# A change to a kernel

A Trainium2 kernel in Tile. Each change is traced through the code before it is run; then its result is given, and at the end why.

## The inputs

From the reference program:

~~~python
D_MODEL = 1024
BATCH = 1
SEQ = 512
DEPTH = 2
DEC_BATCH = 1
DEC_SEQ = 512
PAST_LEN = 128
N_MIXERS = 2
N_FGROUPS = 8
F_GROUP = D_MODEL // N_FGROUPS
HEAD_DIM = 128
N_HEADS = D_MODEL // HEAD_DIM
N_KV_HEADS = 2
KV_GROUP = N_HEADS // N_KV_HEADS
QKV_DIM = (N_HEADS + 2 * N_KV_HEADS) * HEAD_DIM
AXIS_DIM = HEAD_DIM // 2
ROPE_THETA = 10000.0
GRID_W = 64
Q_BLOCK = 128
D_FF = 4 * D_MODEL
EPS = 1e-6
kernel_name = "fourier_gqa_axial_hybrid_encoder"
_drawn_inputs = setup_inputs
def setup_inputs(seed: int = 0) -> dict:
    key = jax.random.key(seed)
    ks = jax.random.split(key, 16)
    n_a = (DEPTH + N_MIXERS - 1) // N_MIXERS
    n_b = DEPTH // N_MIXERS
    f32 = jnp.float32
    def w(k, shape, fan_in):
        return jax.random.normal(k, shape, f32) * (fan_in ** -0.5)
    def gain(k, shape):
        return 1.0 + 0.02 * jax.random.normal(k, shape, f32)
    return {
        "x_prompt": jax.random.normal(ks[0], (BATCH, SEQ, D_MODEL), f32),
        "x_sample": jax.random.normal(ks[1], (DEC_BATCH, DEC_SEQ, D_MODEL), f32),
        "fourier_norm": gain(ks[2], (n_a, D_MODEL)),
        "fourier_w_out": w(ks[3], (n_a, D_MODEL, D_MODEL), D_MODEL),
        "attn_norm": gain(ks[4], (n_b, D_MODEL)),
        "attn_w_qkv": w(ks[5], (n_b, D_MODEL, QKV_DIM), D_MODEL),
        "attn_q_norm": gain(ks[6], (n_b, HEAD_DIM)),
        "attn_k_norm": gain(ks[7], (n_b, HEAD_DIM)),
        "attn_w_o": w(ks[8], (n_b, N_HEADS * HEAD_DIM, D_MODEL), N_HEADS * HEAD_DIM),
        "mlp_norm": gain(ks[9], (DEPTH, D_MODEL)),
        "mlp_w_up": w(ks[10], (DEPTH, D_MODEL, D_FF), D_MODEL),
        "mlp_w_down": w(ks[11], (DEPTH, D_FF, D_MODEL), D_FF),
        "final_norm": gain(ks[12], (D_MODEL,)),
    }
def setup_inputs(seed=0):
    import zlib
    import numpy as np
    out = dict(_drawn_inputs(seed))
    spreads = {}
    factors = {'fourier_norm': 4.252,
     'attn_norm': 8.0,
     'attn_q_norm': 8.0,
     'attn_k_norm': 8.0,
     'final_norm': 2.895}
    for name, (base, spread) in spreads.items():
        noise = np.random.default_rng([zlib.crc32(name.encode()), seed]).standard_normal(out[name].shape)
        drawn = base * np.exp(spread * noise) if base else spread * noise
        out[name] = __import__('jax').numpy.asarray(drawn.astype(out[name].dtype))
    for name, factor in factors.items():
        out[name] = (out[name] * factor).astype(out[name].dtype)
    return out
~~~

## The kernel

This version passes the check below. Parts that the changes do not touch are left out, as marked.

~~~python
import math
from itertools import chain
from contextlib import nullcontext
import numpy as np
import concourse.bass as bass
import concourse.tile as tile
from concourse import mybir
from concourse._compat import with_exitstack
from concourse.masks import make_identity
F32 = mybir.dt.float32
F32R = mybir.dt.float32r
BF16 = mybir.dt.bfloat16
AF = mybir.ActivationFunctionType
ALU = mybir.AluOpType
AX = mybir.AxisListType
P = 128
D = 1024
S = 512
NSEQ = 2
NT = S // P
KC = D // P
DFF = 4096
NF = DFF // P
NH = 8
NKV = 2
HD = 128
EPS = 1e-6
GRID_W = 64
ROPE_THETA = 10000.0
NP = NF // 2
AHEAD = 8
PLAIN = 2
ROW, SUM = ("b11", "b21"), ("b22", "t1", "t2", "t3", "t4")
GROUPS = ((0, 4), (4, 4), (8, 4), (12, 4)), ((2, 4), (6, 4), (10, 2), (12, 4))
GROUPS4 = [(l, g) for l in range(2) for g in range(4) if GROUPS[l][g][1] == 4]
GROUP2, = [g for g in GROUPS[1] if g[1] == 2]
@with_exitstack
def trunk_kernel(ctx, tc, x_in, xt_in, y_out, dcos, dsin, feat, rope, gfour, gcol, grow, gfin,
# ... lines 39 to 41 left out
    cons = ctx.enter_context(tc.tile_pool(name="cons", bufs=1))
    rawp = ctx.enter_context(tc.tile_pool(name="rawp", bufs=5))
    wp = ctx.enter_context(tc.tile_pool(name="wp", bufs=4))
    act = ctx.enter_context(tc.tile_pool(name="act", bufs=38))
    tmp = ctx.enter_context(tc.tile_pool(name="tmp", bufs=8))
    sm = ctx.enter_context(tc.tile_pool(name="sm", bufs=24))
    psp = ctx.enter_context(tc.tile_pool(name="psp", bufs=8, space=bass.MemoryType.PSUM))
    drm = ctx.enter_context(tc.tile_pool(name="drm", bufs=1, space=bass.MemoryType.DRAM))
    n_ = [0]
    def nm(s):
        n_[0] += 1
        return f"{s}_{n_[0]}"
    def slot(shape, dt):
        return act.tile(shape, dt, tag="u4", name=nm("u"))
    def tm(shape=(P, 512), dt=F32):
        return tmp.tile(list(shape), dt, tag="t2", name=nm("t"))
    def small(n=4):
        return sm.tile([P, n], F32, tag="s", name=nm("s"), padded_shape=[P, 8])
    def ps():
        return psp.tile([P, 512], F32, tag="ps", name=nm("ps"))
    def f32(ap):
        return ap.bitcast(F32)
    def mm3(out, lh, ll, rh, rl, first, last):
        nc.tensor.matmul(out, lh, rh, start=first, stop=False)
        nc.tensor.matmul(out, lh, rl, start=False, stop=False)
        nc.tensor.matmul(out, ll, rh, start=False, stop=last)
    def split(dst_hi, dst_lo, src, eng=nc.vector):
        nc.scalar.copy(dst_hi, src)
        eng.tensor_sub(dst_lo, src, f32(dst_hi))
    def split_scaled(dst_hi, dst_lo, src, scale):
        nc.scalar.activation(dst_hi, src, AF.Copy, scale=scale)
        nc.vector.scalar_tensor_tensor(dst_lo, src, scale, f32(dst_hi), ALU.mult, ALU.subtract)
    def load_raw(src, shape=(P, 1024)):
        raw = rawp.tile(list(shape), F32, tag="raw", name=nm("raw"))
        nc.sync.dma_start(raw, src)
        return raw
    def own():
        w = wp.tile([P, 2, 1024], F32R, tag="w", name=nm("w"))
        return w[:, 0], w[:, 1]
    def narrow():
        w = slot([P, 2, 512], F32R)
        return w[:, 0], w[:, 1]
    def halves(raw, n=512, home=own):
        hi, lo = home()
        split(hi[:, : 2 * n], lo[:, : 2 * n], raw)
        return [(hi[:, i * n : (i + 1) * n], lo[:, i * n : (i + 1) * n]) for i in range(2)]
    def lent():
        return slot([P, 1024], F32R), slot([P, 1024], F32R)
    def load_w(src, eng=nc.vector, parts=1, home=own):
        raw = load_raw(src)
        w = home()
        for i in range(parts):
            sl = slice(i * 1024 // parts, (i + 1) * 1024 // parts)
            split(w[0][:, sl], w[1][:, sl], raw[:, sl], eng)
        return w
    def sumsq(xt, out):
        junk = tm((P, 1024), BF16)
        nc.scalar.activation(junk, xt, AF.Square, accum_out=out)
    def rsqrt(out, ss, n, inv, room=None):
        for step in rsqrt_steps(out, ss, n, inv, room=room):
            step()
    def rsqrt_steps(out, ss, n, inv, more=EPS, room=None):
        v, r = small(n)[:, :n], small(n)[:, :n]
        s, t = (small(n)[:, :n], small(n)[:, :n]) if room is None else (room[:, :n], room[:, n : 2 * n])
        return [
            lambda: nc.vector.tensor_scalar(v, ss, inv, more, ALU.mult, ALU.add),
            lambda: nc.scalar.activation(s, ss, AF.Sqrt, scale=inv, bias=eps[:, :1] if more is EPS else more),
            lambda: nc.vector.reciprocal(r, s),
            lambda: nc.vector.tensor_mul(t, r, r) if room is None else nc.scalar.activation(t, r, AF.Square),
            lambda: nc.vector.scalar_tensor_tensor(t, t, -0.5, v, ALU.mult, ALU.mult),
            lambda: nc.vector.scalar_tensor_tensor(out, t, 1.5, r, ALU.add, ALU.mult),
        ]
    xs, acc, apart = {}, {}, {}
    def load_xs(q, src):
        for i in range(4):
            xs[q, i] = slot([P, 2, 512], F32)
            nc.sync.dma_start(xs[q, i], src[i])
    def xt(q, fo):
        return xs[q, fo // 2][:, fo % 2]
    def square(q, fo, n=512, alone=False, first=0):
        if fo == first:
            acc[q] = tm()
        s = acc[q] if fo == first else tm()
        nc.scalar.activation(s[:, :n], xt(q, fo)[:, :n], AF.Square)
        if alone:
            apart[q] = s
        elif fo != first:
            nc.gpsimd.tensor_add(acc[q][:, :n], acc[q][:, :n], s[:, :n])
    def sums(q, n=NT):
        o = ps()
        parts = [acc[q]] + ([apart.pop(q)] if q in apart else [])
        for t in range(n):
            for i, x in enumerate(parts):
                nc.tensor.matmul(o[:, 2 * t : 2 * t + 2], x[:, t * P : (t + 1) * P], ones,
                                 start=i == 0, stop=i == len(parts) - 1)
        return o[:, 0 : 2 * n : 2], o[:, 64:]
    def spread(r, n=NT):
        o, rows = ps()[:, : n * P], tm()
        for t in range(n):
            nc.tensor.transpose(o[:, t * P : (t + 1) * P], r[:, t : t + 1].broadcast_to([P, P]), ident)
        nc.scalar.copy(rows[:, : n * P], o)
        return rows
    def make_h(q, fo, g0):
        h = slot([P, 2, 512], F32R)
        split_scaled(h[:, 0], h[:, 1], xt(q, fo), gc[:, g0 + fo : g0 + fo + 1])
        return h
    park = drm.tile([NSEQ, 4, P, 2, 512], F32, name="park")
    def put_away(q, i):
        nc.sync.dma_start(park[q, i], xs[q, i])
    class Blocks:
        def __init__(self, g0):
            self.g0, self.f, self.r, self.rows, self.b = g0, {}, {}, {}, {}
        def gain(self, q, fo):
            if (q, fo // 2) not in self.f:
                self.f[q, fo // 2] = slot([P, 2, 512], F32)
            nc.scalar.activation(self.f[q, fo // 2][:, fo % 2], xt(q, fo), AF.Copy,
                                 scale=gc[:, self.g0 + fo : self.g0 + fo + 1])
        def root(self, q):
            self.r[q] = small()
            ss, room = sums(q)
            rsqrt(self.r[q][:, :NT], ss, NT, 1.0 / D, room)
        def spread(self, q):
            self.rows[q] = spread(self.r[q])
        def norm(self, q, i):
            f = self.f[q, i]
            nc.vector.tensor_mul(f, f, self.rows[q].unsqueeze(1).broadcast_to([P, 2, 512]))
        def put(self, name, f):
            h = slot([P, 2, 512], F32R), slot([P, 2, 512], F32R)
            split(h[0], h[1], f)
            self.b.setdefault(name, []).append(h)
        def first(self, i):
            self.norm(0, i)
            h = slot([P, 2, 512], F32R), slot([P, 2, 512], F32R)
            nc.scalar.copy(h[0], self.f[0, i])
            self.b.setdefault("b11" if i < 2 else "b21", []).append(h)
        def first_lo(self, i):
            h = self.b["b11" if i < 2 else "b21"][i % 2]
            nc.vector.tensor_sub(h[1], self.f[0, i], f32(h[0]))
# ... lines 180 to 202 left out
        def operand(self, name):
            return [(h[0][:, i], h[1][:, i]) for h in self.b[name] for i in range(2)]
# ... lines 205 to 232 left out
    def load_x(q, t):
        xa[q, t] = slot([P, D], F32)
        nc.sync.dma_start(xa[q, t], x_in[q][t * P : (t + 1) * P, :])
    def table(src, n):
        raw = rawp.tile([P, n], F32, tag="raw", name=nm("raw"))
        nc.sync.dma_start(raw, src)
        return raw
    def w_pair(src, n, a):
        b = slot([P, D], F32)
        nc.sync.dma_start(a[:n], src[0])
        nc.sync.dma_start(b[:n], src[1])
        return a, b
    def begin():
        gr = slot([P, D], F32)
        nc.sync.dma_start(gr, gfour)
        load_x(0, 0)
        load_x(0, 1)
# ... lines 250 to 254 left out
        gc = cons.tile([P, 4 * KC], F32, name="gc")
# ... lines 256 to 260 left out
    eps = cons.tile([P, 1], F32, name="eps")
    nc.vector.memset(eps, EPS)
    mask = cons.tile([P, 1], F32, name="mask")
    nc.vector.memset(mask, 1.0)
    nc.vector.memset(mask[0:1, :], 0.0)
    ones = cons.tile([P, 2], F32, name="ones")
    nc.vector.memset(ones, 1.0)
    ident = cons.tile([P, P], F32, name="ident")
# ... lines 269 to 278 left out
    def table_cos_hi():
        for c in range(2):
            nc.scalar.copy(cosT[c][:, 0], rcos[:, c * 258 : (c + 1) * 258])
    def table_cos_lo(c):
        nc.vector.tensor_sub(cosT[c][:, 1], rcos[:, c * 258 : (c + 1) * 258], f32(cosT[c][:, 0]))
    def table_alt():
        nc.scalar.copy(altT, rcos[:, 516:774])
    def table_sin():
        split(sinT[:, 0], sinT[:, 1], rsin)
    def table_feat():
        split(ft[:, 0], ft[:, 1], rft[:, :256])
        nc.scalar.copy(nyqT, rft[:, 334:846])
        nc.scalar.copy(pickT, rft[:, 256:334])
    ee, oo, ny = {}, {}, {}
    class Front:
        def __init__(self, q, c):
            self.q, self.c = q, c
            self.ss, self.r = small(2), small(2)
            self.steps = rsqrt_steps(self.r[:, :2], self.ss[:, :2], 2, 1.0 / D)
            self.xg, self.p, self.m = [None] * 2, [None] * 2, [None] * 2
        def squares(self, i):
            sumsq(xa[self.q, 2 * self.c + i], self.ss[:, i : i + 1])
        def gain(self, i):
            self.xg[i] = slot([P, D], F32)
            nc.vector.tensor_mul(self.xg[i], xa[self.q, 2 * self.c + i], gr)
        def plus(self, i):
            self.p[i] = tm()
            nc.vector.tensor_add(self.p[i], self.xg[i][:, :512], self.xg[i][:, 512:])
        def plus_there(self, i):
            self.p[i] = self.xg[i][:, :512]
            nc.gpsimd.dma_start(self.p[i], self.xg[i][:, 512:], accum_op=ALU.add)
        def minus(self, i):
            self.m[i] = tm()
            nc.vector.tensor_sub(self.m[i], self.xg[i][:, :512], self.xg[i][:, 512:])
        def chain(self, a, b):
            for step in self.steps[a:b]:
                step()
            if b == 6 and self.c == 0:
                self.rm = small(1)
                nc.vector.tensor_mul(self.rm[:, :1], self.r[:, 1:2], mask)
        def scale(self, some=slice(0, 2)):
            for x in (self.m[0], self.p[0])[some]:
                nc.scalar.activation(x, x, AF.Copy, scale=self.r[:, 0:1])
        def combine(self):
            (p1, p2), (m1, m2), r, w = self.p, self.m, self.r, 8
            stt = nc.vector.scalar_tensor_tensor
            n32 = sm.tile([P, 16], F32, tag="n32", name=nm("n32"), bufs=2)
            n = sm.tile([P, 2, 16], F32R, tag="ny", name=nm("ny"), bufs=4)
# ... lines 327 to 335 left out
        def split_hi(self):
            h = [slot([P, 2, 512], F32R) for _ in range(2)]
            ee[self.q, self.c], oo[self.q, self.c] = h
            for x, y in zip(h, (self.p[0], self.m[1])):
                nc.scalar.copy(x[:, 0], y)
        def split_lo(self):
            for x, y in ((ee, self.p[0]), (oo, self.m[1])):
                x = x[self.q, self.c]
                nc.vector.tensor_sub(x[:, 1], y, f32(x[:, 0]))
        def split_even(self):
            e = slot([P, 2, 512], F32R)
            split(e[:, 0], e[:, 1], self.p[0])
            ee[self.q, self.c] = e
        def split_odd(self):
            o = slot([P, 2, 512], F32R)
            if self.c == 0:
                nc.scalar.activation(self.m[1][0:1, :], self.p[1][0:1, :], AF.Copy, scale=self.r[0:1, 1:2])
            split(o[:, 0], o[:, 1], self.m[1])
            oo[self.q, self.c] = o
        def split(self):
            self.split_even()
            self.split_odd()
    def seq_even(o, lhs, alt, c):
        if c == 1:
            nc.tensor.matmul(o, alt[0], altT, start=False, stop=False)
            nc.tensor.matmul(o, alt[1], altT, start=False, stop=False)
        mm3(o, lhs[0], lhs[1], cosT[c][:, 0], cosT[c][:, 1], c == 0, c == 1)
    def seq_nyq(q, c, o):
        seq_even(o[0:8, :258], [ny[q, c][:, i, 0:8] for i in range(2)],
                 [ny[q, 0][:, i, 8:16] for i in range(2)], c)
    def seq_part(q, j, c, o, v):
        js = slice(j * P, (j + 1) * P)
        seq_even(o[:, :258], [ee[q, c][:, i, js] for i in range(2)],
                 [oo[q, 0][:, i, js] for i in range(2)], c)
        cs = slice(c * 256, (c + 1) * 256)
        mm3(v[:, :256], oo[q, c][:, 0, js], oo[q, c][:, 1, js],
            sinT[:, 0, cs], sinT[:, 1, cs], c == 0, c == 1)
    def seq_evac(o, v):
        a, b = slot([P, 2, 258], F32R), tm((P, 2, 256), F32R)
        split(a[:, 0], a[:, 1], o[:, :258])
        split(b[:, 0], b[:, 1], v[:, :256])
        return a, b
# ... lines 378 to 392 left out
    def nyq_out(q, en):
        t = slot([P, 258], F32R)[0:72]
        nc.scalar.copy(t, en[0:72, :258])
        nc.vector.tensor_sub(t[64:72], en[64:72, :258], f32(t[64:72]))
        un[q] = t
# ... lines 398 to 400 left out
        on, ov = ps(), [(ps(), ps()) for _ in range(3)]
# ... lines 402 to 428 left out
    class Fold:
        def __init__(self, j):
            self.j = j
            a = rawp.tile([P, D], F32, tag="raw", name=nm("raw")) if j < 3 else slot([P, D], F32)
            self.a, self.b = w_pair(w_four[:, j], P, a)
        def minus(self):
            nc.vector.tensor_sub(self.b, self.a, self.b)
            nc.gpsimd.dma_start(self.a, w_four[1, self.j], accum_op=ALU.add)
        def odd(self):
            hi, lo = lent()
            split(hi, lo, self.b)
            wo.append((hi, lo))
        def even_hi(self):
            self.w = own()
            nc.scalar.copy(self.w[0], self.a)
        def even_lo(self):
            w = self.w
            nc.vector.tensor_sub(w[1], self.a, f32(w[0]))
            we[self.j] = w
    class FoldNyq:
        def __init__(self):
            self.w = slot([P, D], F32R)[0:72]
            nc.gpsimd.memset(f32(self.w), 0.0)
            self.d = drm.tile([2, 8, D], F32, name="nyq")
        def load(self):
            self.h = slot([P, 4, 64], F32R)
            nc.sync.dma_start(f32(self.h[:, 2:]), w_nyq)
        def combine(self):
            h, ab = self.h, f32(self.h[:, 2:])
            nc.vector.tensor_sub(ab[:, 0], ab[:, 0], ab[:, 1])
            nc.scalar.copy(h[:, 0], ab[:, 0])
            nc.vector.tensor_sub(h[:, 1], ab[:, 0], f32(h[:, 0]))
            nc.sync.dma_start(self.d.rearrange("i a (b f) -> (a b) i f", b=16), f32(h[:, :2]))
            for r, i in ((0, 0), (32, 1), (64, 0)):
                nc.sync.dma_start(f32(self.w[r : r + 8]), self.d[i])
    def outs(q, fos, ws, c0, n, extra=None):
        o = [ps()[:, :n] for _ in fos]
        def lhs(w, fo):
            return w[:, fo * P : (fo + 1) * P]
# ... lines 468 to 476 left out
    def even_outs(q, fos):
        return outs(q, fos, we, 0, 258, (wn.w, un[q]))
    def odd_outs(q, fos):
        return outs(q, fos, wo, 256, 256)
    def even_add(q, fo, o):
        x = xt(q, fo)
        nc.vector.tensor_add(x[:, :257], o[:, :257], x[:, :257])
        nc.vector.tensor_add(x[:, 257:], o[:, 1:256], x[:, 257:])
    def odd_add(q, fo, o):
        x = xt(q, fo)
        nc.vector.tensor_add(x[:, 1:256], o[:, 1:256], x[:, 1:256])
        nc.vector.tensor_sub(x[:, 257:], x[:, 257:], o[:, 1:256])
    def odd_put(q, fo, o):
        x = xt(q, fo)
        nc.scalar.copy(x[:, 1:256], o[:, 1:256])
        nc.scalar.activation(x[:, 257:], o[:, 1:256], AF.Copy, scale=-1.0)
    def even_put(q, fo, o):
        x = xt(q, fo)
        both = x.rearrange("p (h n) -> p h n", h=2)
        nc.vector.tensor_add(both[:, :, 1:], o[:, 1:256].unsqueeze(1).broadcast_to([P, 2, 255]), both[:, :, 1:])
        nc.scalar.copy(x[:, 0:257:256], o[:, 0:257:256])
    def add_input(q, i):
        nc.gpsimd.dma_start(xs[q, i], xt_in[q][i], accum_op=ALU.add)
    ET = mybir.EngineType
    with tc.manual_schedule(engines={ET.PE, ET.Activation, ET.DVE, ET.Pool, ET.SP}):
# ... lines 502 to 574 left out
        for fo in range(2):
# ... lines 576 to 578 left out
        for fo in range(2, 4):
# ... lines 580 to 582 left out
        for fo in range(4, 6):
# ... lines 584 to 590 left out
        for fo in range(6, 8):
            odd_put(0, fo, o[fo])
        def even(fo):
            even_put(0, fo, even_outs(0, [fo])[0])
            if fo % 2:
                add_input(0, fo // 2)
# ... lines 597 to 619 left out
        def hook1(at, j):
            if at == "seq":
                if j < 3:
                    square(0, j)
            else:
                square(0, 3 + j)
                if j == 3:
                    square(0, 7, alone=True)
        transform(1, hook=hook1)
        for fo in range(KC):
            e, = even_outs(1, [fo])
            even_add(1, fo, e)
            if fo < 4:
                for i in range(2 * fo, 2 * fo + 2):
                    blocks.gain(0, i)
                if fo != 2:
                    put_away(0, fo)
            if fo == 2:
                blocks.root(0)
# ... lines 639 to 645 left out
        def gain1(fo):
            blocks.gain(1, fo)
            if fo % 2:
                put_away(1, fo // 2)
        for fo in range(KC):
            odd_add(1, fo, odd_outs(1, [fo])[0])
            if fo == 7:
                rows.append(halves(raws[3]))
            if fo:
                square(1, fo - 1)
            if fo > 1:
                gain1(fo - 2)
# ... lines 658 to 661 left out
            if fo == 5:
                rows.append(halves(raws[2]))
        square(1, KC - 1, alone=True)
        for fo in range(KC - 2, KC):
            gain1(fo)
    def project(q, fo, ws, parts, n=512):
        o, fs, x = ps(), slice(fo * P, (fo + 1) * P), xt(q, fo)
        for k in range(len(parts)):
            w, a = ws[k], parts[k]
            mm3(o[:, :n], w[0][:, fs], w[1][:, fs], a[0][:, :n], a[1][:, :n], k == 0, k == len(parts) - 1)
        nc.vector.tensor_add(x[:, :n], o[:, :n], x[:, :n])
    spill = [{op: [drm.tile([n, P, 512], F32, name=f"spill_{l}_{op}_{g}") for g, (_, n) in enumerate(GROUPS[l])]
              for op in ROW + SUM} for l in range(2)]
    plain = [drm.tile([P, 2, 512], F32, name=f"plain_{f}") for f in range(2 * PLAIN)]
    def product(o, w, h, first=True):
        n = len(h)
        for k in range(n):
            sl = slice(k * P, (k + 1) * P)
            for i, (x, y) in enumerate(((0, 0), (0, 1), (1, 0))):
                nc.tensor.matmul(o, w[x][:, sl], h[k][y], start=first and k + i == 0,
                                 stop=k == n - 1 and i == 2, skip_group_check=not first)
    def first_product(l, blocks, rows, ahead):
        b = blocks.operand
        def put(op, p, src, queue):
            for g, (p0, n) in enumerate(GROUPS[l]):
                if p0 <= p < p0 + n:
                    (nc.scalar if op in ("b11", "b21", "b22") else queue).dma_start(spill[l][op][g][p - p0], src)
        def squares(t, src):
            nc.scalar.activation(t, src, AF.Relu)
            nc.scalar.activation(t, t, AF.Square)
        class Pair:
            def __init__(self, p):
                self.p, self.late = p, p >= AHEAD
            def load(self):
                self.raw = load_raw(w_up[l, 2 * self.p])
            def split_row(self):
                self.row = halves(self.raw)
            def first(self):
                self.t = slot([P, 2, 512], F32)
                self.o = ps()
                product(self.o, self.row[0], b("b11"))
                nc.scalar.copy(self.t[:, 0], self.o)
            def second(self):
                product(self.o, self.row[1], b("b21"), False)
                squares(self.t[:, 1], self.o)
            def load_sums(self):
                if self.p < AHEAD:
                    self.load()
                self.r1 = load_raw(w_up[l, 2 * self.p + 1])
            def sums_13(self):
                raw, r1 = self.raw, self.r1
                a11, a21, a22 = raw[:, :512], r1[:, :512], r1[:, 512:]
                self.s = rawp.tile([P, 1024], F32, tag="raw", name=nm("raw"))
                s = self.s
                nc.vector.tensor_sub(s[:, 512:], a11, a21)
                nc.vector.tensor_add(a21, a21, a22)
            def sum_2(self):
                nc.vector.tensor_sub(self.s[:, :512], self.r1[:, :512], self.raw[:, :512])
            def sum_4(self):
                self.x4 = tm()
                nc.vector.tensor_sub(self.x4, self.raw[:, 512:], self.s[:, :512])
            def split_23(self):
                self.s2, self.s3 = halves(self.s)
            def split_1(self):
                self.s1, self.a22 = halves(self.r1)
            def split_4(self):
                h = slot([P, 2, 512], F32R)
                self.s4 = h[:, 0], h[:, 1]
                split(*self.s4, self.x4)
            def rest(self, nxt, fill=iter(())):
# ... lines 732 to 734 left out
                nc.vector.tensor_add(u2, ob, t[:, 0])
                if nxt and nxt.late and not self.late:
                    nxt.split_row()
                product(oc, self.s3, b("t3"))
                nc.vector.tensor_add(u3, oc, u2)
                if self.late:
                    self.second()
                if nxt and self.p:
                    nxt.sums_13()
                if self.late and nxt:
                    nxt.split_row()
                next(fill, None)
                product(od, self.s1, b("t1"))
                nc.vector.tensor_add(u3, od, u3)
                squares(u3, u3)
                if nxt and not self.p:
                    nxt.sums_13()
                if nxt:
                    nxt.sum_2()
                    nxt.split_23()
                product(oc, self.a22, b("t4"), False)
                next(fill, None)
                v = tm()
# ... lines 758 to 768 left out
                return t[:, 1], t[:, 0], v, u3
            def out(self, b11, b12, b21, b22, eng=nc.gpsimd, queue=nc.sync):
                p = self.p
                if l and p < PLAIN:
                    for i, x in enumerate((b11, b12, b21, b22)):
                        nc.scalar.dma_start(plain[2 * p + i // 2][:, i % 2], x)
# ... lines 775 to 786 left out
        for p in range(AHEAD):
            if p == 4:
                blocks.spread(1)
            pair = pairs[p]
            if p < len(rows):
                pair.row = rows[p]
            else:
# ... lines 794 to 813 left out
        for _ in todo:
# ... lines 815 to 818 left out
        def early(ahead):
            pairs[-1].first()
            pairs[-1].second()
            pairs[-1].late = False
            for _ in range(3):
                yield next(ahead)
        for p, pair in enumerate(pairs[:-1]):
            if p >= AHEAD:
                pair.first()
            with tc.manual_schedule(engines={ET.DVE}) if p < AHEAD else nullcontext():
                done = pair.rest(pairs[p + 1], early(ahead) if p == NP - 2 else iter(()))
            if p + 2 < NP:
# ... lines 831 to 833 left out
            if p == NP - 3:
                next(ahead)
            pair.out(*done, queue=nc.sync if p < NP - 2 else nc.gpsimd)
        with tc.manual_schedule(engines={ET.DVE, ET.SP, ET.PE}):
            done = pairs[-1].rest(None, ahead)
        with tc.manual_schedule(engines={ET.SP}):
            for _ in ahead:
                pass
            pairs[-1].out(*done, nc.vector)
    def second_product(l, blocks, rows, late=lambda: None, ready=lambda m: None):
        e, new = [], [True] * 4
        there = set()
        def fetch(op, g, n):
            h = []
            for k in range(0, n, 2):
                hi, lo = slot([P, 2, 512], F32R), slot([P, 2, 512], F32R)
                nc.sync.dma_start(f32(lo), spill[l][op][g][k : k + 2].rearrange("n p f -> p n f"))
                h.append((hi, lo))
            return h
        def put(op, h):
            for hi, lo in h:
                split(hi, lo, f32(lo))
            b[op] = b.get(op, []) + [(hi[:, i], lo[:, i]) for hi, lo in h for i in range(2)]
        def add(x, o):
            nc.vector.tensor_add(x, o, x)
        def add_e(m, o):
            if new[m]:
                nc.scalar.copy(e[m], o)
            else:
                add(e[m], o)
            new[m] = False
        def residual(q, m):
            if (q, m) not in there:
                xs[q, m] = slot([P, 2, 512], F32)
                nc.sync.dma_start(xs[q, m], park[q, m])
                there.add((q, m))
            return xs[q, m]
        early, rows_early, there_later = {}, {}, []
        def row_raw(m, g, n):
            if (0, m, g) in early:
                return early[0, m, g]
            return load_raw(w_row4[GROUPS4.index((l, g)), m] if n == 4 else w_row2[m], (P, 2, n * P))
        def sums_raw(m, g, n):
            if (1, m, g) in early:
                return early[1, m, g]
            w = w_sum4[GROUPS4.index((l, g)), m] if n == 4 else w_sum2[m]
            s = rawp.tile([P, 2, n * P], F32, tag="raw", name=nm("raw"))
            nc.sync.dma_start(s[:, 1], w[:, 1])
            nc.gpsimd.dma_start(s[:, 1], w[:, 3], accum_op=ALU.add)
            return [s] + [load_raw(w[:, i : i + 2], (P, 2, n * P)) for i in (0, 2)]
        class Row:
            def __init__(self, m, g, n):
                self.m, self.g, self.n = m, g, n
            def load(self):
                residual(0, self.m)
                self.raw = None if self.m in rows_early else row_raw(self.m, self.g, self.n)
            def split(self):
                self.w = rows_early.pop(self.m, None) or halves(self.raw, self.n * P, (own, narrow)[self.n == 2])
            def first(self):
                self.o = ps()
                assert held["b11"] == self.g
                product(self.o, self.w[0], b["b11"])
                add_e(self.m, self.o)
            def second(self):
                assert held["b21"] == self.g
                product(self.o, self.w[1], b["b21"], False)
                add(xs[0, self.m][:, 0], self.o)
        class Sums:
            def __init__(self, m, g, n):
                self.m, self.g, self.n, self.o = m, g, n, {}
            def load(self):
                for q in range(NSEQ):
                    residual(q, self.m)
                self.s, self.x, self.y = sums_raw(self.m, self.g, self.n)
            def sum_23(self):
                a21, a11, a22 = self.x[:, 1], self.y[:, 0], self.y[:, 1]
                nc.vector.tensor_sub(a11, a11, a21)
                nc.vector.tensor_sub(self.s[:, 0], a22, a11)
            def split_12(self):
                self.s2, self.s1 = halves(self.s, self.n * P, (own, narrow)[self.n == 2])
            def sum_4(self):
                nc.vector.tensor_sub(self.x[:, 0], self.x[:, 0], self.s[:, 0])
            def split_4(self):
                hi, lo = (own, narrow)[self.n == 2]()
                self.s4 = hi[:, : self.n * P], lo[:, : self.n * P]
                split(*self.s4, self.x[:, 0])
            def split_3(self):
                self.s3, self.a22 = halves(self.y, self.n * P, (own, narrow)[self.n == 2])
            def go(self, i):
                m, x0, x1 = self.m, xs[0, self.m], xs[1, self.m]
                op, name, bank, dst = ((("s1", "t1", 5, x1[:, 1])), ("s3", "t3", 7, x1[:, 1]), ("s2", "t2", 6, None),
                                       ("s4", "b22", 5, x1[:, 0]), ("a22", "t4", 7, x0[:, 1]))[i]
                assert held[name] == self.g
                first = bank not in self.o
                if first:
                    self.o[bank] = ps()
                product(self.o[bank], getattr(self, op), b[name], first)
                if dst is None:
                    add_e(m, self.o[bank])
                else:
                    add(dst, self.o[bank])
        steps = [(16 * g + 4 * m if i else 16 * g - 8 + 4 * m if g else m - 4, i, m, g, n)
                 for i in range(2) for g, (_, n) in enumerate(GROUPS[l]) for m in range(4)]
        held = dict.fromkeys(ROW + SUM, 0)
        b, left = {}, [len(steps) // 4] * 4
        def ahead():
            h = fetch("b11", 0, 4)
# ... lines 941 to 945 left out
            raws.append(row_raw(1, 0, 4))
            h1 = fetch("t1", 0, 4)
            yield
            residual(0, 0)
            h3 = fetch("t3", 0, 4)
            yield
            put("b21", h)
            yield
            rows_early[0] = halves(raws[0], 4 * P)
            put("t1", h1)
            yield
            rows_early[1] = halves(raws[1], 4 * P)
            for m in range(2, 4):
                early[0, m, 0] = row_raw(m, 0, 4)
                residual(0, m - 1)
            there_later.append(("t3", h3))
            for op in ("t2", "b22", "t4"):
                there_later.append((op, fetch(op, 0, 4)))
                if op == "t2":
                    residual(0, 3)
                    early[1, 0, 0] = sums_raw(0, 0, 4)
            residual(1, 0)
        def finish(m):
            left[m] -= 1
            if left[m] == 0:
                nc.vector.tensor_add(xs[0, m][:, 1], xs[0, m][:, 1], e[m])
                nc.vector.tensor_add(xs[1, m], xs[1, m], e[m].unsqueeze(1).broadcast_to([P, 2, 512]))
                ready(m)
        first_product(l, blocks, rows, ahead)
        e += [tm() for _ in range(4)]
        items, waiting = [], []
        for _, i, m, g, n in sorted(steps):
            if i:
                items.append((waiting, Sums(m, g, n)))
                waiting = []
            else:
                waiting.append(Row(m, g, n))
        assert not waiting
        later = [[2, op, 0, h] for op, h in there_later[1:]]
        def change(op, g):
            if g + 1 < len(GROUPS[l]):
                later.append([0, op, g + 1, fetch(op, g + 1, GROUPS[l][g + 1][1])])
        rows, sums = items[0]
        items[0] = [], sums
        with tc.manual_schedule(engines={ET.PE, ET.Activation, ET.DVE}):
            for r in rows:
                r.load()
                r.split()
            sums.load()
            rows[0].first()
            rows[1].first()
            put(*there_later[0])
            sums.sum_23()
            sums.sum_4()
            rows[2].first()
            rows[3].first()
            for r, step in zip(rows, (sums.split_12, sums.split_4, sums.split_3, lambda: None)):
                r.second()
                step()
            for r in rows:
                finish(r.m)
        def hook():
            for x in later:
                x[0] += 1
            if later and later[0][0] > 2:
                _, op, g, h = later.pop(0)
                b.pop(op, None)
                put(op, h)
                held[op] = g
        for k, (rows, sums) in enumerate(items):
            nrows, nsums = items[k + 1] if k + 1 < len(items) else ([], None)
            end = sums.m if sums.g == len(GROUPS[l]) - 1 else -1
            if end in (0, 2):
                late()
            with tc.manual_schedule(engines={ET.PE}):
                for r in rows:
                    r.first()
                    if r.m == 3:
                        change("b11", r.g)
                for r in nrows:
                    r.load()
                hook()
                for i, op in enumerate(("t1", "t3", "t2", "b22", "t4")):
                    sums.go(i)
                    if sums.m == 3:
                        change(op, sums.g)
                    if i == 0 and nsums:
                        nsums.load()
                    if i == 1:
                        for r in rows:
                            r.second()
                            if r.m == 3:
                                change("b21", r.g)
                        if end == 1:
                            late()
                            late()
                        hook()
                        for r in nrows:
                            r.split()
                    if i == 4 and nsums:
                        nsums.split_3()
                    hook()
                    if k == 0 and i in (2, 4):
                        change(ROW[i // 4], 0)
                    if i == 2 and nsums:
                        nsums.sum_23()
                        nsums.split_12()
                    if i == 3 and nsums:
                        nsums.sum_4()
                        nsums.split_4()
            for r in rows:
                finish(r.m)
            finish(sums.m)
    hT, rs, wkv = [[], []], [], []
    def token_scale(q):
        r = sm.tile([P, NT], F32, tag="rs", name=nm("rs"), bufs=2)
        ss, room = sums(q)
        rsqrt(r, ss, NT, 1.0 / D, room)
        rs.append(r)
    def late():
        raw = slot([P, 1024], F32)
        nc.sync.dma_start(raw, w_qkv[2, len(wkv)])
        wkv.append(lent())
        split(*wkv[-1], raw)
    def ready(m):
        for q in range(NSEQ):
            for fo in range(2 * m, 2 * m + 2):
                hT[q].append(make_h(q, fo, KC))
                square(q, fo)
            put_away(q, m)
    second_product(0, blocks, rows, late, ready)
    gb = tm((P, 4, HD))
    nc.sync.dma_start(gb, grow.to_broadcast([P, 4, HD]))
    rraw = rawp.tile([P, 2, NT, HD], F32, tag="raw", name=nm("raw"))
    nc.sync.dma_start(rraw, rope)
    rt = {}
    for which, sc in (("q", HD ** -0.5), ("k", 1.0)):
        r = slot([P, 2, NT, HD], F32)
        gi = 0 if which == "q" else 2
        for i in range(2):
            for t in range(NT):
                nc.vector.scalar_tensor_tensor(r[:, i, t], rraw[:, i, t], sc, gb[:, gi + i],
                                               ALU.mult, ALU.mult)
        rt[which] = r
    def qkv(cg, q, t, ws, k0=0, k1=KC, o=None):
        o = ps() if o is None else o
        cols = slice(t * P, (t + 1) * P)
        for k in range(k0, k1):
            w = ws[k // 2]
            c = (k % 2) * 512
            mm3(o, hT[q][k][:, 0, cols], hT[q][k][:, 1, cols],
                w[0][:, c : c + 512], w[1][:, c : c + 512], k == 0, k == KC - 1)
        return o
    def head_squares(raw, h0, n, ss, scale=1.0):
        junk = tm((P, n * HD), BF16)
        for h in range(h0, h0 + n):
            nc.scalar.activation(junk[:, (h - h0) * HD : (h - h0 + 1) * HD], raw[:, h * HD : (h + 1) * HD],
                                 AF.Square, scale=scale, accum_out=ss[:, h : h + 1])
    def norm_rope(raw, nh, table, ts, outs, ss=None, step=None, eng=nc.vector, scale=None):
        n = nh * len(ts)
        step = nh if step is None else step
        if ss is None:
            ss = small(n)
# ... lines 1109 to 1116 left out
        for f in steps[2:]:
            f()
        if scale is not None:
            nc.vector.tensor_scalar(r[:, :n], r[:, :n], scale, 1.0, ALU.mult, ALU.mult)
        yield
        for h0 in range(0, n, step):
            t = ts[h0 // nh]
            y = raw[:, h0 * HD : (h0 + step) * HD].rearrange("p (h d) -> p h d", h=step)
            x = y if scale is None else tm((P, step, HD))
            for i in range(step):
                nc.scalar.activation(x[:, i], y[:, i], AF.Copy, scale=r[:, h0 + i : h0 + i + 1])
            def every(ap):
                return ap.unsqueeze(1).broadcast_to([P, step, ap.shape[-1]])
            if eng is nc.vector:
                yield
            t1, t2 = [tm((P, step, HD)) for _ in range(2)]
            eng.tensor_mul(t1, x, every(table[:, 0, t]))
            for b in range(2):
                sl, other = slice(b * 64, b * 64 + 64), slice(64 - b * 64, 128 - b * 64)
                nc.vector.tensor_mul(t2[:, :, sl], x[:, :, other], every(table[:, 1, t, sl]))
            for i in range(0, step, 2):
                nc.gpsimd.tensor_add(outs[(h0 + i) // 2].rearrange("p (h d) -> p h d", h=2),
                                     t1[:, i : i + 2], t2[:, i : i + 2])
            yield
    vt, kr, kT, qr = {}, {}, {}, {}
    heads_out, ahead = Blocks(None), []
    def transpose_k(q):
        for h in range(NKV):
            pt = ps()
            for t in range(NT):
                nc.tensor.transpose(pt[:, t * P : (t + 1) * P],
                                    kr[q][:, t, h * HD : (h + 1) * HD], ident)
            kk = slot([P, 2, 512], F32R)
            split(kk[:, 0], kk[:, 1], pt)
            kT[q, h] = kk
    def transpose_q(q, h):
        pt = ps()
        c = (h % 2) * HD
        for t in range(NT):
            nc.tensor.transpose(pt[:, t * P : (t + 1) * P], qr[q, h // 2][:, t, c : c + HD], ident)
        qT = slot([P, 2, 512], F32R)
        split(qT[:, 0], qT[:, 1], pt)
        return qT
    def scores(q, h, qT, t):
        kk = kT[q, h // 4]
        s = ps()
        cols = slice(t * P, (t + 1) * P)
        mm3(s, qT[:, 0, cols], qT[:, 1, cols], kk[:, 0], kk[:, 1], True, True)
        m, sm_ = small(1), small(1)
        nc.vector.tensor_reduce(m[:, :1], s, AX.X, ALU.max, negate=True)
        p = tm()
        nc.scalar.activation(p, s, AF.Exp, bias=m[:, :1], accum_out=sm_[:, :1])
        nc.vector.reciprocal(sm_[:, :1], sm_[:, :1])
        nc.gpsimd.tensor_scalar(p, p, sm_[:, :1], 1.0, ALU.mult, ALU.mult)
        return p
    def transpose_p(probs, sc):
        pt = ps()
        for t in range(NT):
            nc.tensor.transpose(pt[:, t * P : (t + 1) * P], probs[t][:, sc * P : (sc + 1) * P], ident)
        k = slot([P, 2, 512], F32R)
        split(k[:, 0], k[:, 1], pt)
        return k
# ... lines 1179 to 1194 left out
    kept = [drm.tile([4, P, 2, 512], F32, name=f"kept_{m}") for m in range(4)]
    def load_parts(m):
        r = [rawp.tile([P, 1024], F32R, tag="raw", name=nm("raw")) for _ in range(2)]
        for i in range(2):
            nc.sync.dma_start(f32(r[i]), w_o[m, 1 - i])
        return r
    def keep():
        r = load_parts(0)
        yield
        for m in range(4):
            x1, x2, y1, y2 = [x[:, i : i + 512] for x in r for i in (0, 512)]
            def put(i, x):
                h = tm((P, 512), F32R)
                split_in_place(h, x)
                nc.sync.dma_start(kept[m][i][:, 0], f32(h))
                nc.gpsimd.dma_start(kept[m][i][:, 1], f32(x))
            def add(out, a, b, op=ALU.subtract):
                nc.vector.tensor_tensor(out=f32(out), in0=f32(a), in1=f32(b), op=op)
# ... lines 1213 to 1227 left out
    def split_in_place(h, x):
        nc.scalar.copy(h, f32(x))
        nc.vector.tensor_sub(x, f32(x), f32(h))
    def load_kept():
        w, i = None, len(ahead)
        if i < 4:
            raw, w = slot([P, 1024], F32), own()
            nc.sync.dma_start(raw, w_o[i, 0])
        elif i in (8, 9):
            w = load_w(w_a22[i - 8])
        else:
            t = wp.tile([P, 2, 1024], F32R, tag="w", name=nm("w"))
            for j in range(2):
                m, k = (2 * (i % 2) + j, i // 2 - 1) if i < 8 else (i - 10, 3 * j)
                nc.sync.dma_start(f32(t)[:, :, j * 512 : j * 512 + 512], kept[m][k])
            w = t[:, 0], t[:, 1]
        ahead.append([(w[0][:, c : c + 512], w[1][:, c : c + 512]) for c in (0, 512)])
# ... lines 1245 to 1247 left out
    transposes = {(0, 0, 0): 0, (0, 1, 0): 1}
    begun = [qkv(2, 0, t, wkv, 0, KC - 2) for t in range(NT)]
    token_scale(0)
    keeping, turned = keep(), iter(())
    ws = {2: wkv}
    def next_ws(cg):
        ws[cg], raw = [], []
        for u in range(4):
            raw.append(load_raw(w_qkv[cg, u]))
            if u:
                yield
                split_ws(cg, raw[u - 1])
        yield
        split_ws(cg, raw[3])
        yield
    def split_ws(cg, raw):
        w = (own if len(ws[cg]) < 2 else lent)()
        split(*w, raw)
        ws[cg].append(w)
    def tile_qkv(cg, q, t):
        if (cg, q, t) in transposes:
            transpose_k(transposes[cg, q, t])
        if (cg, q) == (2, 0):
            o = qkv(cg, q, t, ws[cg], KC - 2, KC, begun[t])
        else:
            o = qkv(cg, q, t, ws[cg])
# ... lines 1274 to 1282 left out
        raw = slot([P, 512], F32)
        nc.scalar.activation(raw, o, AF.Copy, scale=r)
        return norm_rope(raw, 4, rt["q"], [t], outs)
    with tc.manual_schedule(engines={ET.Activation, ET.DVE}):
        for cg in (2, 0, 1):
            later = next_ws({2: 0, 0: 1}[cg]) if cg != 1 else iter(())
            for q in range(NSEQ):
                if cg == 2:
                    vt[q] = (slot([P, NT, 256], F32R), slot([P, NT, 256], F32R))
# ... lines 1292 to 1295 left out
                for t in range(NT if (cg, q) != (1, 1) else 2):
# ... lines 1297 to 1305 left out
                    for _ in turned:
                        pass
                    if q or t or cg == 0:
                        next(later, None)
                    if cg != 2 or q or t == 3:
                        next(keeping, None)
                    turned = todo
            for _ in later:
                pass
    heads = [(q, h) for q in range(NSEQ) for h in range(NH)]
    raw, ss = slot([P, 1024], F32), small(8)
    with tc.manual_schedule(engines={ET.Activation}):
        o = qkv(1, 1, 2, ws[1])
        probs = [scores(*heads[0], first, t) for t in range(NT)]
        nc.scalar.activation(raw[:, :512], o, AF.Copy, scale=rs[1][:, 2:3])
        qT = transpose_q(*heads[1])
        for _ in turned:
# ... lines 1323 to 1352 left out
    def add(x, o):
        nc.vector.tensor_add(x, o, x)
    def turn(*steps):
        for i in range(5):
            if i < 4:
                yield i, 0
            if i:
                yield i - 1, 1
    with tc.manual_schedule(engines={ET.PE}):
# ... lines 1362 to 1423 left out
        raw = load_raw(plain[f], (P, 2, 512))
# ... lines 1425 to 1428 left out
    gf = rawp.tile([P, D], F32, tag="raw", name="gf")
    nc.sync.dma_start(gf, gfin.to_broadcast([P, D]))
    class Out:
        def __init__(self, parts=1):
            self.ss, self.r = small(parts), small(1)[:, 0:1]
        def square(self, x, i=0):
            junk = tm((P, x.shape[-1]), BF16)
            nc.scalar.activation(junk, x, AF.Square, accum_out=self.ss[:, i : i + 1])
        def root(self, i):
            more = small(1)[:, 0:1]
            steps = rsqrt_steps(self.r, self.ss[:, i : i + 1], 1, 1.0 / D, more)
            if i > 1:
                nc.vector.tensor_add(more, self.ss[:, 0:1], self.ss[:, 1:2])
            nc.vector.tensor_scalar(more, more if i > 1 else self.ss[:, 0:1], 1.0 / D, EPS, ALU.mult, ALU.add)
            return steps
    class OutT:
        def __init__(self, q, n):
            self.q, self.n, self.r, self.y = q, n, small(n), []
        def gain(self, fo):
            if fo % 2 == 0:
                self.y.append(slot([P, 2, self.n * P], F32))
            nc.scalar.activation(self.y[fo // 2][:, fo % 2], xt(self.q, fo)[:, : self.n * P], AF.Copy,
                                 scale=gc[:, 3 * KC + fo : 3 * KC + fo + 1])
        def root(self):
            ss, room = sums(self.q, self.n)
            rsqrt(self.r[:, : self.n], ss, self.n, 1.0 / D, room)
        def spread(self):
            self.rows = spread(self.r, self.n)[:, : self.n * P]
        def write(self, i):
            nc.vector.tensor_mul(self.y[i], self.y[i], self.rows.unsqueeze(1).broadcast_to([P, 2, self.n * P]))
            nc.sync.dma_start(y_out[self.q][i], self.y[i])
    def tokens(t):
        x = slot([P, D], F32)
        for h in range(2):
            o = ps()
            for k in range(4):
                nc.tensor.transpose(o[:, k * P : (k + 1) * P], xt(1, 4 * h + k)[:, t * P : (t + 1) * P], ident)
            nc.scalar.copy(x[:, h * 512 : (h + 1) * 512], o)
        return x
    with tc.manual_schedule(engines={ET.PE, ET.Activation, ET.DVE, ET.Pool, ET.SP}):
        oa, ob, oc, oe = OutT(0, 4), OutT(1, 2), Out(2), Out(3)
        for fo in range(KC):
# ... lines 1471 to 1474 left out
        for fo in range(KC):
# ... lines 1476 to 1487 left out
        def tile(t, c0, c1, at=0, mid=lambda: None):
            o = ps()[:, : c1 - c0]
            for k in range(len(ats)):
                ak, wk = ats[k][1], ws[k]
                cols = slice(t * P, (t + 1) * P)
                mm3(o, ak[0][:, cols], ak[1][:, cols], wk[0][:, c0:c1], wk[1][:, c0:c1], k == 0, k == len(ats) - 1)
                if k == at:
                    mid()
            return o
        def add(x, o, c0, c1):
            nc.vector.tensor_add(x[:, c0:c1], o, x[:, c0:c1])
        def write(x, y, r, i):
            sl = slice(i * 512, i * 512 + 512)
            nc.vector.scalar_tensor_tensor(y[:, sl], x[:, sl], r, gf[:, sl], ALU.mult, ALU.mult)
# ... lines 1502 to 1512 left out
        for step in root[:2]:
            step()
        ob.write(3)
        for step in root[2:]:
# ... lines 1517 to 1532 left out
        for step in root[2:]:
# ... lines 1534 to 1538 left out
TOK = np.concatenate([np.arange(128), [256], np.arange(511, 384, -1),
                      np.arange(128, 256), np.arange(384, 256, -1)])
TOKT = np.concatenate([np.arange(257), np.arange(511, 256, -1)])
_D0 = np.arange(8)[:, None] * 128
FEA = np.concatenate([(_D0 + np.arange(64)).reshape(-1),
                      (_D0 + np.concatenate([[64], np.arange(127, 64, -1)])).reshape(-1)])
def _constants():
# ... lines 1546 to 1576 left out
    col = np.tile(np.arange(GRID_W, dtype=f), S // GRID_W)
# ... lines 1578 to 1583 left out
def kernel(**inputs):
# ... lines 1585 to 1589 left out
    def cols(g):
        return g.reshape(KC, P).T
    def rows(x):
        return x.reshape(S, D)[TOK][:, FEA]
    def pairs(x):
        return x.reshape(S, D)[TOKT].T.reshape(4, 2, P, S).swapaxes(1, 2)
    def down(p0, n, blocks):
        w = i["mlp_w_down"].reshape(2, NF // 2, 2, P, 4, 2, P)[:, p0 : p0 + n]
        return np.stack([w[:, :, int(b[1]) - 1, :, :, int(b[0]) - 1].transpose(0, 3, 2, 1, 4).reshape(2, 4, P, n * P)
                         for b in blocks.split()], axis=3)
# ... lines 1600 to 1606 left out
    arrays = {
# ... lines 1608 to 1615 left out
        "gfour": np.tile(i["fourier_norm"][:, FEA], (P, 1)),
# ... lines 1617 to 1634 left out
    ap = {k: nc.dram_tensor(k, v.shape, mybir.dt.from_np(v.dtype), kind="ExternalInput").ap()
          for k, v in arrays.items()}
    outs = [nc.dram_tensor(n, s, F32, kind="ExternalOutput").ap()
# ... lines 1638 to 1645 left out
    def tokens(y):
        return y.swapaxes(1, 2).reshape(D, -1).T
# ... lines 1648 to 1654 left out
~~~

## The check

Each version is built for the chip and then run in the instruction-level simulator with its race detector on. The run must end, and the outputs must be finite and agree with the reference within bounds. A version can fail by a data race, a semaphore race, a deadlock, NaN or inf, wrong values, a read of memory that it has not written, or a refusal by the build. The simulator fills memory that was never written with NaN and refuses most reads of bytes that still belong to an earlier tile. Tile gives a tile its slot at its first write; tiles of one tag take their slots in the order in which the code first writes them, while other ready work may be reordered; a deadlock over slots is found when the kernel is built. The race detector takes semaphore waits and drains, with what follows from them, as order. Queue order serves between TensorE's matmuls and transposes, except in the row-tile case below; on another engine it does not order a compute instruction's write after an earlier compute instruction's read, whatever the distance. It also counts as data races, when nothing orders them, two engines on one PSUM bank and 32-partition quadrant, reads included; two matmuls from different row tiles of one tiling mode into one bank and quadrant; and two Pool instructions in which different Q7 cores both read or both write the same 16 partitions, the cores being counted from each operand's start partition. A wait on an engine's compute instruction covers its earlier compute instructions. Most reads of SBUF or PSUM bytes last written under another tensor's name are refused, padding included.

## Change 1, to the kernel above

~~~diff
--- before.py
+++ after.py
@@ -1,4 +1,5 @@
 import math
+from functools import partial
 from itertools import chain
 from contextlib import nullcontext
 import numpy as np
@@ -970,10 +971,13 @@
             if left[m] == 0:
                 nc.vector.tensor_add(xs[0, m][:, 1], xs[0, m][:, 1], e[m])
                 nc.vector.tensor_add(xs[1, m], xs[1, m], e[m].unsqueeze(1).broadcast_to([P, 2, 512]))
-                ready(m)
+                after.extend(ready(m) or ())
+        def some(n=1):
+            for _ in range(min(n, len(after))):
+                after.pop(0)()
         first_product(l, blocks, rows, ahead)
         e += [tm() for _ in range(4)]
-        items, waiting = [], []
+        items, waiting, after = [], [], []
         for _, i, m, g, n in sorted(steps):
             if i:
                 items.append((waiting, Sums(m, g, n)))
@@ -1017,7 +1021,8 @@
             end = sums.m if sums.g == len(GROUPS[l]) - 1 else -1
             if end in (0, 2):
                 late()
-            with tc.manual_schedule(engines={ET.PE}):
+            ordered = l == 0 and k > len(items) - 3
+            with tc.manual_schedule(engines={ET.PE, ET.DVE} if ordered else {ET.PE}):
                 for r in rows:
                     r.first()
                     if r.m == 3:
@@ -1053,9 +1058,12 @@
                     if i == 3 and nsums:
                         nsums.sum_4()
                         nsums.split_4()
+                    some(1 if ordered else len(after))
             for r in rows:
                 finish(r.m)
             finish(sums.m)
+            if not (l == 0 and k > len(items) - 4) or not nsums:
+                some(len(after))
     hT, rs, wkv = [[], []], [], []
     def token_scale(q):
         r = sm.tile([P, NT], F32, tag="rs", name=nm("rs"), bufs=2)
@@ -1068,11 +1076,12 @@
         wkv.append(lent())
         split(*wkv[-1], raw)
     def ready(m):
-        for q in range(NSEQ):
-            for fo in range(2 * m, 2 * m + 2):
-                hT[q].append(make_h(q, fo, KC))
-                square(q, fo)
-            put_away(q, m)
+        def step(q, fo):
+            hT[q].append(make_h(q, fo, KC))
+            square(q, fo)
+            if fo % 2:
+                put_away(q, m)
+        return [partial(step, q, fo) for q in range(NSEQ) for fo in range(2 * m, 2 * m + 2)]
     second_product(0, blocks, rows, late, ready)
     gb = tm((P, 4, HD))
     nc.sync.dma_start(gb, grow.to_broadcast([P, 4, HD]))
~~~

### Trace

1. The diff, hunk by hunk.
- Hunk 1 imports `partial`.
- Hunk 2: `finish` stores what `ready(m)` returns in `after`; `some(n)` pops and calls up to n entries; `after` is bound beside `items`.
- Hunk 3: `ordered = l == 0 and k > len(items) - 3` adds `ET.DVE` to the manual schedule of those items.
- Hunk 4: `some(1 if ordered else len(after))` ends each trip of the `i` loop; after `finish(sums.m)` a conditional `some(len(after))` drains the list.
- Hunk 5: `ready(m)` returns four closures `step(q, fo)`. Each runs `make_h` (tag "u4"), `square` (tag "t2", `acc[q]`) and, for odd `fo`, `put_away(q, m)` (DRAM `park`).

2. Names. `finish` and `some` read `after` as a closure variable. It is bound after `first_product` returns, and the first `finish` call comes later, in the block for `items[0]`. For the layer 1 call, left out, the default `ready=lambda m: None` gives `None or ()`, and `ordered` is false there. In `step`, `m` is the argument of its own `ready` call and `q`, `fo` are bound by `partial`, so no late binding occurs.

3. The items for l = 0. `GROUPS[0]` has 4 groups, so `steps` has 2·4·4 = 32 entries and `left[m]` = 32 // 4 = 8: four Rows and four Sums per m.
- Sums keys are 16g + 4m; for g = 3 they are 48, 52, 56, 60.
- Row keys for g = 3 are 40, 44, 48, 52. At an equal key i = 0 sorts first.
- There are 16 items, k = 4g + m. Row(0,3) goes to item 10 (key 40), Row(1,3) to 11, Row(2,3) to 12, Row(3,3) to 13. Items 14 and 15 have no rows.
- The last decrement of `left[m]` is Sums(m,3): m = 0, 1, 2, 3 finish at the ends of k = 12, 13, 14, 15.

4. When each step is traced. `ordered` is k > 13. The end drain runs when k ≤ 12 or `nsums` is None.
- k = 12: `after` gets ready(0); 12 > 12 is false, so it drains at once, as before.
- k = 13: not ordered, `after` is empty in the `i` loop. `finish(1)` adds four steps; 13 > 12 and `nsums` exists, so they stay.
- k = 14: ordered. i = 0..3 pop (0,2), (0,3), (1,2), (1,3); i = 4 has min(1, 0) = 0. `finish(2)` adds four that stay.
- k = 15: i = 0..3 pop (0,4), (0,5), (1,4), (1,5). `finish(3)` adds four, `nsums` is None, all drain.
All 16 steps run once, and `hT[q]` is appended in the order fo = 0..7, which `qkv` indexes as `hT[q][k]`.

5. Does a deferred step read other data? `step` reads `xt(q, fo)` = `xs[q, fo // 2][:, fo % 2]`. Steps of m = 1 run in item 14, whose `go` writes `xs[0, 2]`, `xs[1, 2]` and `e[2]`. `nsums.load()` calls `residual(q, 3)`, and (q, 3) is already in `there`, so nothing is rebound. Steps of m = 2 run in item 15, which writes only `xs[·, 3]` and `e[3]`. The two adds in `finish(m)` are traced before `after.extend`, so every read follows the last write of its tile. `put_away(q, m)` under `fo % 2` fires at fo = 2m + 1, once per (q, m), after both halves were read: the same eight DMAs into `park[q, m]`.

6. The sum of squares. `square(q, 0)` creates `acc[q]` at k = 12; later calls add on GpSimd in rising fo, each `tensor_add(acc[q], acc[q], s)` over 128 partitions from partition 0, so a Q7 core meets only its own 16 partitions. `token_scale(0)` reads `acc[0]` after `second_product` returns, with `after` empty.

7. Tag "t2", 8 slots. Live through items 12 to 15: `e[m]` not yet finished, `acc[0]`, `acc[1]` and the passing `s` of each `square`. At k = 14 that is e[2], e[3], two `acc`, and `s`: at most 4 + 4 = 8 even if none of this item's four `s` were freed, those of k = 12 being freed. Each `s` is freed by one Pool add that needs only `acc[q]` and `s`. No cycle forms on this tag.

8. Tag "u4", 38 slots. Does deferral raise the pressure, so that a first write waits on a release behind it? Count at items 14 and 15 for g = 3, n = 4.
- Eight `xs` tiles (they may be freed after `put_away`).
- Operands: each `fetch(op, g, 4)` is 2 pairs = 4 slots; t1, t3, t2, b22, t4 give 20. b11 and b21 were last read at item 13 by Row(3,3). `change(op, 3)` fetches nothing, as g + 1 = 4.
- `late()`: end = 0 once, end = 1 twice, end = 2 once, so `wkv` holds 4 × 2 = 8 slots from the start of item 14, plus a passing `raw`.
- `hT`: 4 after k = 12.
At the start of item 14: `xs[·, 0]` were put away at k = 12, so 6 + 20 + 8 + 4 = 38, and the fourth `late()` needs its `raw` for the duration of the split: 39 while `raw`, hi and lo coexist.

9. Follow that count. Before `late()` at k = 14: `xs[·, 1..3]` 6, operands 20, `wkv` 6, `hT` 4, total 36, which is 2 free. `late()` writes `raw` (37), then `split` writes hi (38), then lo needs a 39th while `raw` is still read by `tensor_sub(dst_lo, src, f32(dst_hi))`. A release must come from elsewhere. In the passing code the matching point has `hT` 8 written earlier in tag order and `xs[·, 1]` released: 4 + 20 + 6 + 8 = 38, with `raw`, hi, lo still to come, 41. That code passes, so releases come from item 14's products, which do not depend on `late()`: but the operands are also read by item 15. The count of 20 must be checked.

10. Resolving it. In item 15 each operand is released after its `go(i)`: t1 frees 4 slots after go(0). In the passing code only PE is ordered, so item 14 and item 15 products, whose weights use tags "w" and "raw" and whose adds are free DVE work, run past the stalled `late()` and free t1. Slots then arrive. That explains the pass at 41.

11. The changed code orders DVE in items 14 and 15. `late()` at k = 14 stands outside the `with`, so its `tensor_sub` may be outside that order. But step (0,2) is inside: `make_h` writes hi on ScalarE and lo by a DVE `scalar_tensor_tensor` into a new "u4" slot, after go(0) of item 14. Tiles of one tag are first written in code order, so this `h` comes after `raw`, hi and lo of the fourth `late()`. By step 9 lo is the 39th slot. Possible releases: `xs[·, 1]` need the deferred steps, which come behind lo; `xs[·, 2]` need item 14 to finish, whose later DVE adds stand behind the DVE half of `make_h` (0,2); `xs[·, 3]` and the operands need item 15; `hT` and `wkv` are read by `qkv`; `raw` needs lo. None can happen first.

12. Uncertainty in the count. `ahead` and `rest` are partly left out. All eight `xs` come from `residual` as `slot`. The weights use `own` as n = 4. The 36 counts only tiles the printed lines keep live, so hidden tiles could only add. Recount: 6 + 5·4 + 3·2 + 4 = 36. I take `manual_schedule` here as an order of DVE instructions; as such, it closes the cycle.

13. Forecast. Names, data order and values hold (steps 2 to 7). The slot count gives a cycle on tag "u4": lo of the fourth `late()` needs slot 39, `h` of step (0,2) waits behind it, and every release waits behind that step on ordered DVE. It holds on every schedule and should be found at build as a deadlock.

Verdict before the run: it deadlocks (chance of passing: 10 in 100).

### Result

The version deadlocked.

~~~text
DeadlockException: Deadlock detected!
Tile u_900_5941 (needed by I-5943, InstTensorTensor from kernel.py::71) is waiting for a slot of tag 'u4' of pool 'act' (bufs=38); all of that tag's slots are held by u_597_3816, u_599_3820, u_604_3828, u_633_4040, u_652_4158, u_665_4273, u_830_5513, u_831_5514, u_832_5516, u_833_5517, u_838_5540, u_839_5541, u_840_5543, u_841_5544, u_844_5580, u_845_5581, u_846_5583, u_847_5584, u_849_5608, u_850_5609, u_851_5611, u_852_5612, u_854_5631, u_855_5632, u_856_5634, u_857_5635, u_860_5647, u_861_5648, u_874_5783, u_876_5788, u_878_5795, u_880_5800, u_889_5873, u_890_5874, u_892_5879, u_893_5880, u [cut]
Tile raw_974_6381 (needed by I-6382, InstDMACopy from kernel.py::77) is waiting for a slot of tag 'raw' of pool 'rawp' (bufs=5); all of that tag's slots are held by raw_902_5960, raw_903_5963, raw_904_5965, raw_938_6189, raw_973_6379.
If the tiles on a line above must be live at the same time, raise bufs= for their tag or give some of them another tag.
  line 1648, in kernel: with _tile.TileContext(nc) as tc:
~~~

## Trying a fix

Steps 9 and 11 found it: `u_900_5941`, wanted by I-5943 from line 71, is the fourth `late()`'s lo. Of 38 holders, 36 print before the cut: six `xs`, twenty operands, six `wkv`, four `hT`; `raw` and hi likely fill the rest. `raw_974_6381` is likely a consequence.

~~~diff
--- before.py
+++ after.py
@@ -1042,5 +1042,5 @@
                             if r.m == 3:
                                 change("b21", r.g)
-                        if end == 1:
+                        if end == 3:
                             late()
                             late()
~~~

Two `late()` calls move to item 15. Item 14 starts with 32 slots; its `late()` peaks at 35 and leaves 34, and the deferred steps peak at 37. In item 15, 36 slots plus step (0,4) minus t1 and t3 give 29, and two calls add at most six. All four weights still exist before `qkv`. The new DVE splits inside ordered item 15, and schedules in left-out code, are the risk. Chance of passing: 83 in 100.

The patched version passed the check.

The patched version passed the check; it was not run on a chip. The pass bears out the slot count, but shows neither the forecast's peaks nor what filled the two unprinted holders, which the try marked as likely. The patch cures the fault for the check and keeps both the deferral and the ordered DVE. It gives up placing two weight loads and their splits under item 13; they now stand inside ordered item 15.

## Why change 1 failed

The deciding rule comes from the slot order stated with the check: a tile takes its slot at its first write, in code order within a tag, so the `make_h` tiles of a deferred step cannot pass the waiting lo. Before the change, four `make_h` tiles of `ready(1)` were traced ahead of that `late()` and `put_away` let 2 slots go. DVE was not ordered, so item 15's first product could still run and free t1's 4 slots.

On a chip. The build stops while the instructions are being ordered, so no program exists and nothing reaches a chip.

The trace in hindsight. Steps 9 and 11 decided it: the count of 36 before the fourth `late()`, its lo as slot 39, and the ordered DVE half of `make_h` ahead of the releases. One remark in step 9 is false: in the passing code item 14's products free no "u4" slot, and the release comes from item 15's first product, as step 10 corrects. Steps 10 to 12 rested on a guess about how `manual_schedule` chains DVE work, and step 12 also on the left-out parts of `ahead` and `rest`. The deadlock, and the pass of the patched version with DVE still ordered, agree with that reading. The checks of values and order in steps 5 to 7 could not be tested by the build that stopped; the patched version, which keeps the deferred steps, passed with them.

To carry over. When a change defers work that allocates or frees tiles of a nearly full tag, or adds an engine to a manual schedule, count that tag's live tiles at each first write. Then check that the instruction that frees the next slot does not stand behind the waiting write, in tag order or in the engine's order.
